# A change to a kernel

A Trainium2 kernel in Tile for eight cores. Each change is traced through the code before it is run; then its result is given, and at the end why.

## The inputs

From the reference program:

~~~python
D_MODEL = 1024
BATCH = 1
SEQ = 128
DEPTH = 1
DEC_BATCH = 1
DEC_SEQ = 256
PAST_LEN = 128
GRID_W = 64
FOURIER_WIDTH = D_MODEL
N_FOURIER_GROUPS = 8
FOURIER_GROUP_DIM = FOURIER_WIDTH // N_FOURIER_GROUPS
N_RET_HEADS = D_MODEL // 256
RET_HEAD_DIM = 128
RET_WIDTH = N_RET_HEADS * RET_HEAD_DIM
CHUNK = 128
IN_WIDTH = FOURIER_WIDTH + 4 * RET_WIDTH + 2 * D_MODEL
N_EXPERTS = 64
N_EXPERT_GROUPS = 8
TOPK_GROUPS = 4
TOP_K = 8
EXPERT_DIM = 256
SHARED_DIM = 256
ROUTED_SCALE = 2.5
ROPE_BASE = 10000.0
EPS = 1e-6
kernel_name = 'hybrid_fnet_retention_moe_diffusion_step'
_drawn_inputs = setup_float32
def setup_float32(seed: int = 0) -> dict:
    key = jax.random.key(0)
    ks = jax.random.split(key, 32)
    f32 = jnp.float32
    n = lambda i, shape, s: jax.random.normal(ks[i], shape, f32) * s
    gam = 1.0 - 2.0 ** (-5.0 - jnp.arange(N_RET_HEADS, dtype=f32))
    decay0 = jnp.log(gam) - jnp.log1p(-gam)
    st_shape = (DEC_BATCH, DEPTH, N_RET_HEADS, RET_HEAD_DIM, RET_HEAD_DIM)
    return {
        'x_prompt': n(0, (BATCH, SEQ, D_MODEL), 1.0),
        'x_sample': n(1, (DEC_BATCH, DEC_SEQ, D_MODEL), 1.0),
        'state_ret_fwd': n(2, st_shape, 0.5),
        'state_ret_bwd': n(3, st_shape, 0.5),
        'c': n(4, (DEC_BATCH, D_MODEL), 1.0),
        'c_ctx': n(5, (D_MODEL,), 1.0),
        'w_ada': n(6, (DEPTH, D_MODEL, 6 * D_MODEL), 0.5 * D_MODEL ** -0.5),
        'b_ada': n(7, (DEPTH, 6 * D_MODEL), 0.02),
        'norm1_g': 1.0 + n(8, (DEPTH, D_MODEL), 0.01),
        'norm2_g': 1.0 + n(9, (DEPTH, D_MODEL), 0.01),
        'w_in': n(10, (DEPTH, D_MODEL, IN_WIDTH), D_MODEL ** -0.5),
        'ret_decay_fwd': decay0[None] + n(11, (DEPTH, N_RET_HEADS), 0.01),
        'ret_decay_bwd': decay0[None] + n(12, (DEPTH, N_RET_HEADS), 0.01),
        'ret_gn_g': 1.0 + n(13, (DEPTH, RET_WIDTH), 0.01),
        'w_four_out': n(14, (DEPTH, FOURIER_WIDTH, D_MODEL), FOURIER_WIDTH ** -0.5),
        'w_ret_out': n(15, (DEPTH, RET_WIDTH, D_MODEL), RET_WIDTH ** -0.5),
        'w_out': n(16, (DEPTH, D_MODEL, D_MODEL), D_MODEL ** -0.5),
        'w_router': n(17, (DEPTH, D_MODEL, N_EXPERTS), D_MODEL ** -0.5),
        'router_bias': n(18, (DEPTH, N_EXPERTS), 0.01),
        'w_exp_gate': n(19, (DEPTH, N_EXPERTS, D_MODEL, EXPERT_DIM), D_MODEL ** -0.5),
        'w_exp_up': n(20, (DEPTH, N_EXPERTS, D_MODEL, EXPERT_DIM), D_MODEL ** -0.5),
        'w_exp_down': n(21, (DEPTH, N_EXPERTS, EXPERT_DIM, D_MODEL), EXPERT_DIM ** -0.5),
        'w_shared_gate': n(22, (DEPTH, D_MODEL, SHARED_DIM), D_MODEL ** -0.5),
        'w_shared_up': n(23, (DEPTH, D_MODEL, SHARED_DIM), D_MODEL ** -0.5),
        'w_shared_down': n(24, (DEPTH, SHARED_DIM, D_MODEL), SHARED_DIM ** -0.5),
        'final_norm_g': 1.0 + n(25, (D_MODEL,), 0.01),
    }
def setup_float32(seed=0):
    import zlib
    import numpy as np
    out = dict(_drawn_inputs(seed))
    spreads = {}
    factors = {'state_ret_fwd': 5.785,
     'state_ret_bwd': 4.86,
     'norm1_g': 5.297,
     'norm2_g': 3.075,
     'ret_gn_g': 6.639,
     'final_norm_g': 5.604}
    for name, (base, spread) in spreads.items():
        noise = np.random.default_rng([zlib.crc32(name.encode()), seed]).standard_normal(out[name].shape)
        drawn = base * np.exp(spread * noise) if base else spread * noise
        out[name] = __import__('jax').numpy.asarray(drawn.astype(out[name].dtype))
    for name, factor in factors.items():
        out[name] = (out[name] * factor).astype(out[name].dtype)
    return out
def setup_inputs():
    return {k: jnp.asarray(v).astype(jnp.bfloat16) for k, v in setup_float32(0).items()}
~~~

## The kernel

This version passes the check below. Parts that the changes do not touch are left out, as marked.

~~~python
import numpy as np
import ml_dtypes
from concourse import mybir, bass
BF = mybir.dt.bfloat16
F32 = mybir.dt.float32
F32R = mybir.dt.float32r
AF = mybir.ActivationFunctionType
ALU = mybir.AluOpType
AX = mybir.AxisListType
PE8 = ("core_a", "core_b", "hbm")
PE4 = ("core_a", "core_b")
EPS = 1e-6
def input_shard_spec():
    return {
        "w_exp_gate": (None, PE8, None, None),
        "w_exp_up": (None, PE8, None, None),
        "w_exp_down": (None, PE8, None, None),
        "state_ret_fwd": (None, None, PE4, None, None),
        "state_ret_bwd": (None, None, PE4, None, None),
        "ret_decay_fwd": (None, PE4),
        "ret_decay_bwd": (None, PE4),
        "ret_gn_g": (None, PE4),
    }
def _bf(a):
    return np.ascontiguousarray(a.astype(np.float32).astype(ml_dtypes.bfloat16))
def _tables():
    nf = 32
    inv = 10000.0 ** (-np.arange(nf, dtype=np.float64) / nf)
    r = np.repeat(np.arange(4), 64).astype(np.float64)
    c = np.tile(np.arange(64), 4).astype(np.float64)
    ang = np.concatenate([r[:, None] * inv, r[:, None] * inv, c[:, None] * inv, c[:, None] * inv], -1)
    cosT, sinT = np.cos(ang).T, np.sin(ang).T
    rot = np.zeros((128, 128))
# ... lines 34 to 37 left out
    def dft(n):
        k = np.arange(n)
        a = 2 * np.pi * np.outer(k, k) / n
        return np.cos(a) / np.sqrt(n), np.sin(a) / np.sqrt(n)
    cd, sd = dft(128)
    c2, s2 = dft(256)
    ident = np.eye(128)
    center = np.eye(128) - 1.0 / 128
    t = np.concatenate([cd, sd, -sd, c2[0:128], -s2[0:128]], 1).astype(np.float32)
    hi = t.astype(ml_dtypes.bfloat16)
    lo = (t - hi.astype(np.float32)).astype(ml_dtypes.bfloat16)
    bf = np.ascontiguousarray(np.concatenate([_bf(ident), _bf(rot.T), _bf(center), hi, lo, _bf(np.triu(np.ones((128, 128))))], 1))
    f32 = np.ascontiguousarray(np.concatenate([cosT, sinT], 1).astype(np.float32))
    return bf, f32
def kernel(tc, ins, outs):
    nc = tc.nc
    G8 = [list(range(8))]
    V, S, T, P = nc.vector, nc.scalar, nc.tensor, nc.gpsimd
    pid = nc.partition_id()
# ... lines 57 to 61 left out
    es = ExitStack()
    sb = es.enter_context(tc.sbuf_pool(name="sb", bufs=1))
    es.enter_context(tc.manual_schedule(engines={mybir.EngineType.SP, mybir.EngineType.Pool}))
    es1 = ExitStack()
    p1 = es1.enter_context(tc.sbuf_pool(name="p1", bufs=1))
    EARLY = set("""idi zz cf win hTh hTl hfull0 hfull1 junk2 ei emx emn darg DT uh ul vec vec2 fh fl fsb s0 sgc
        qh kh ql kl rope_a0 rope_a1 rope_b0 rope_b1 qf kf vh vl sg gsg pTf pTh pTl crs of oh ol osq orr qw ktw ktwl iq rsB""".split())
    def tile(shape, dt, name):
        return (p1 if name in EARLY else sb).tile(shape, dt, name=name)
    vec = tile([73, 128], BF, "vec")
    vec2 = tile([16, 128], BF, "vec2")
    nc.scalar.dma_start(out=vec2[0:8, :], in_=ins["c"][0].rearrange("(a b) -> a b", b=128))
    nc.scalar.dma_start(out=vec2[8:16, :], in_=ins["c_ctx"].rearrange("(a b) -> a b", b=128))
    x_sb = p1.tile([128, 3, 1024], BF, name="x_sb", tag="x_sb")
    wada = ins["w_ada"][0].rearrange("(k p) n -> p k n", p=128)
    wa1 = sb.tile([128, 8, 256], BF, name="wa1", tag="wsd")
    nc.sync.dma_start(out=x_sb[:, 0, :], in_=ins["x_sample"][0][0:128, :])
    nc.sync.dma_start(out=wa1[:], in_=wada[:, :, bass.ds(pid * 256, 256)])
    nc.scalar.dma_start(out=x_sb[:, 1, :], in_=ins["x_sample"][0][128:256, :])
    nc.sync.dma_start(out=x_sb[:, 2, :], in_=ins["x_prompt"][0])
    cb = tile([128, bft.shape[1]], BF, "cb")
    idi = tile([128, 128], F32, "idi")
    P.iota(idi[:], [[1, 128]], base=0, channel_multiplier=-1, allow_small_or_imprecise_dtypes=True)
    ident_t = tile([128, 128], BF, "ident")
    V.tensor_scalar(ident_t[:], idi[:], 0.0, None, ALU.is_equal)
    ident = ident_t[:]
    m1a = tile([128, 8, 4], F32, "m1a")
    rx = tile([128, 8, 200], F32, "rx")
    blk = tc.collective(replica_groups=G8, shared_outs=[m1a[:], rx[:]], sems=2)
    cc = blk.__enter__()
    zt = tile([128, 128], BF, "zt")
    V.memset(zt[:], 0.0)
    zz = tile([128, 512], BF, "zz")
    V.memset(zz[:], 0.0)
    P.dma_start(out=vec[0:48, :], in_=ins["b_ada"][0].rearrange("(a b) -> a b", b=128))
    P.dma_start(out=vec[48:56, :], in_=ins["norm1_g"][0].rearrange("(a b) -> a b", b=128))
    P.dma_start(out=vec[72:73, :], in_=ins["ret_gn_g"][:, :])
    P.dma_start(out=vec[56:64, :], in_=ins["norm2_g"][0].rearrange("(a b) -> a b", b=128))
    P.dma_start(out=vec[64:72, :], in_=ins["final_norm_g"].rearrange("(a b) -> a b", b=128))
    win = tile([128, 8, 896], BF, "win")
    wi = ins["w_in"][0].rearrange("(k p) n -> p k n", p=128)
    def load_qkvg(j):
        nc.sync.dma_start(out=win[:, :, j * 128:(j + 1) * 128], in_=wi[:, :, bass.ds(1024 + 512 * j + hid_ * 128, 128)])
    dec = tile([128, 2], BF, "dec")
    P.dma_start(out=dec[:, 0:1], in_=ins["ret_decay_fwd"][:, :].broadcast_to([128, 1]))
    P.dma_start(out=dec[:, 1:2], in_=ins["ret_decay_bwd"][:, :].broadcast_to([128, 1]))
    cf = tile([128, f32t.shape[1]], F32, "cf")
    s0 = tile([128, 2, 128], BF, "s0")
    xo = tile([48, 1024], BF, "xo")
    wa2 = sb.tile([128, 8, 512], BF, name="wa2", tag="wsg")
# ... lines 112 to 115 left out
    rbias = tile([48, 64], BF, "rbias")
    nc.sync.dma_start(out=win[:, :, 512:640], in_=wi[:, :, bass.ds(pid * 128, 128)])
    def load_mid():
        load_qkvg(0)
        load_qkvg(1)
        nc.sync.dma_start(out=cb[:, 128:], in_=bft_d[:, 128:])
        load_qkvg(2)
        load_qkvg(3)
        nc.sync.dma_start(out=cf[:], in_=f32_d[:, :])
        nc.sync.dma_start(out=s0[:, 0, :], in_=ins["state_ret_fwd"][0, 0, 0])
        nc.sync.dma_start(out=s0[:, 1, :], in_=ins["state_ret_bwd"][0, 0, 0])
        nc.sync.dma_start(out=win[:, :, 640:896], in_=wi[:, :, bass.ds(3072 + pid * 256, 256)])
        nc.sync.dma_start(out=wa2[:], in_=wada[:, :, bass.ds(2048 + pid * 512, 512)])
        nc.sync.dma_start(out=xo[0:32, :], in_=ins["x_sample"][0][bass.ds(pid * 32, 32), :])
        nc.sync.dma_start(out=xo[32:48, :], in_=ins["x_prompt"][0][bass.ds(pid * 16, 16), :])
        nc.sync.dma_start(out=wfo[:], in_=ins["w_four_out"][0].rearrange("(k p) n -> p k n", p=128))
        nc.sync.dma_start(out=wro[:], in_=ins["w_ret_out"][0].rearrange("(k p) n -> p k n", p=128))
        nc.sync.dma_start(out=wout[:], in_=ins["w_out"][0].rearrange("(k p) n -> p k n", p=128))
        nc.sync.dma_start(out=wrt[:], in_=ins["w_router"][0].rearrange("(k p) n -> p k n", p=128))
        nc.sync.dma_start(out=rbias[:], in_=ins["router_bias"][:, :].broadcast_to([48, 64]))
    weg, wed = [], []
    def alloc_experts(pool, es_):
        for e in es_:
            weg.append(pool.tile([128, 8, 512], BF, name=f"weg{e}"))
            wed.append(pool.tile([128, 2, 1024], BF, name=f"wed{e}"))
    def load_expert(e):
        g, d = weg[e], wed[e]
        nc.sync.dma_start(out=g[:, :, 0:256], in_=ins["w_exp_gate"][0, e].rearrange("(k p) n -> p k n", p=128))
        nc.sync.dma_start(out=g[:, :, 256:512], in_=ins["w_exp_up"][0, e].rearrange("(k p) n -> p k n", p=128))
        nc.sync.dma_start(out=d[:], in_=ins["w_exp_down"][0, e].rearrange("(k p) n -> p k n", p=128))
    def hold(e):
        for t_ in (weg[e][0:1, 0, 0:1], weg[e][0:1, 0, 256:257], wed[e][0:1, 0, 0:1]):
            P.memset(t_, 0.0)
    NPRE = 2
    alloc_experts(sb, range(NPRE))
    o = 0
    def nxt(n):
        nonlocal o
        r = cb[:, o:o + n]
        o += n
        return r
    _, rotT, center = [nxt(128) for _ in range(3)]
    TB = []
    for _ in range(2):
        cdsd, msd, c2a, ms2a = nxt(256), nxt(128), nxt(256), nxt(256)
        TB.append(dict(cdsd=cdsd, cd=cdsd[:, 0:128], msd=msd, ce=c2a[:, 0:256:2], co=c2a[:, 1:256:2], se=ms2a[:, 0:256:2], so=ms2a[:, 1:256:2]))
    tri = nxt(128)
    cosT, sinT = cf[:, 0:256], cf[:, 256:512]
    def const(val, dt, name):
        t = tile([128, 128], dt, name)
        V.memset(t[:].bitcast(F32) if dt == F32R else t[:], val)
        return t
    onesf = const(1.0, F32, "onesf")
    def split(hi, lo, src):
        S.copy(hi, src)
        V.tensor_tensor(lo, src, hi, ALU.subtract)
    mhalf = sb.tile([128, 3], F32, name="mhalf")
    P.memset(mhalf[:], -0.5)
    def diag_bcast(out, rs, n, w):
        for t in range(n):
            dg = diagt[0:w, t, 0:w]
            V.tensor_scalar(dg, ident[0:w, 0:w], rs[:, t:t + 1], None, ALU.mult)
            T.matmul(out[:, t * w:(t + 1) * w], onesf[0:w, :], dg, start=True, stop=True)
    diagt = sb.tile([128, 3, 128], F32, name="diagt")
    onec = sb.tile([128, 2], F32R, name="onec")
    V.memset(onec[:].bitcast(F32), 1.0)
    with tc.psum_pool(name="ps1", bufs=1) as ps:
        def pt(shape, dt, tag, bufs):
            return ps.tile(shape, dt, name=tag, tag=tag, bufs=bufs)
        def mod_mm(wt, nt, name, tag):
            mp = pt([128, nt, 2, 2], F32, tag, 1)
            for j in range(nt):
                for k in range(8):
                    T.matmul(mp[:, j], wt[:, k, j * 128:(j + 1) * 128], scTk[:, k], start=(k == 0), stop=(k == 7))
            mlo = tile([128, nt, 2], F32, name + "lo")
            V.tensor_copy(mlo[:], mp[:, :, 1])
            m = tile([128, nt * 2], F32, name)
            V.tensor_tensor(m[:].rearrange("p (t c) -> p t c", c=2), mp[:, :, 0], mlo[:], ALU.add)
            return m
        vT = tile([128, 96], F32, "vT")
# ... lines 196 to 202 left out
        junk3 = p1.tile([128, 1024], BF, name="junk3")
        xT = p1.tile([128, 8, 384], BF, name="xT")
        def xtrans(t):
            xp = pt([128, 8, 128], BF, ("b0", "b1", "b2")[t], 1)
            for d in range(8):
                T.transpose(xp[:, d, :], x_sb[:, t, d * 128:(d + 1) * 128], ident)
            return lambda: S.copy(xT[:, :, t * 128:(t + 1) * 128], xp[:])
        with tc.manual_schedule(engines={mybir.EngineType.PE, mybir.EngineType.DVE, mybir.EngineType.Activation}):
            warm = pt([128, 512], F32, "a0", 1)
            def heat(n, rhs):
                for i in range(n):
                    T.matmul(warm[:, 0:rhs.shape[-1]], zz[:, 0:128], rhs, start=True, stop=True)
# ... lines 215 to 230 left out
            P.memset(win[0:1, 0, 0:1], 0.0)
            cc.wait_inc(cc.sems[0], inc, acquire=[m1a[:]])
            load_mid()
            V.scalar_tensor_tensor(junk2[:, 0:512], x_sb[:, 2, 0:512], 1.0, x_sb[:, 2, 0:512], ALU.mult, ALU.mult, accum_out=ss[:, 2:3])
# ... lines 235 to 254 left out
            def xnorm(d):
                xns[d] = p1.tile([128, 384], F32, name="xn", bufs=3)
                V.tensor_tensor(xns[d][:], xT[:, d, :], rsB[:], ALU.mult)
# ... lines 258 to 262 left out
            for d in range(8):
                hf = p1.tile([128, 384], F32, name="hf", bufs=3)
# ... lines 265 to 270 left out
            dx = sb.tile([128, 2], F32, name="dx")
            V.tensor_copy(dx[:], dec[:])
            dab = sb.tile([128, 2], F32, name="dab")
# ... lines 274 to 277 left out
            lg = sb.tile([128, 2], F32, name="lg")
# ... lines 279 to 289 left out
            DT = tile([128, 512], F32, "DT")
# ... lines 291 to 302 left out
        pay = p1.tile([128, 8, 200], F32, name="pay", tag="x_sb")
        lateb = p1.tile([128, 12, 512], BF, name="lateb")
        def late(a, n, dt):
            v = lateb[:, a:a + n, :].rearrange("p a b -> p (a b)")
            return (v.bitcast(F32) if dt == F32 else v).rearrange("p (t c) -> p t c", t=3)
        def shard(ap384, item, fn):
            fn(pay[:, :, item * 48:item * 48 + 32], ap384[:, 0:256].rearrange("p (s j) -> p s j", s=8))
            fn(pay[:, :, item * 48 + 32:item * 48 + 48], ap384[:, 256:384].rearrange("p (s j) -> p s j", s=8))
        def bank(tag, shape=(128, 384), dt=F32):
            return ps.tile(list(shape), dt, name=tag, tag=tag)
        def proj_step(pp, col, d):
            for h in range(2):
                T.matmul(pp[:], win[:, d, col:col + 128], hT[h][:, d, :], start=(d == 0 and h == 0), stop=(d == 7 and h == 1))
        def mm3(out, lhs, rhs, start=True, stop=True):
            T.matmul(out, lhs[0], rhs[0], start=start, stop=False)
            T.matmul(out, lhs[0], rhs[1], start=False, stop=False)
            T.matmul(out, lhs[1], rhs[0], start=False, stop=stop)
        def tb(n):
            return (TB[0][n], TB[1][n])
        def sl(hl, *ix):
            return (hl[0][ix], hl[1][ix])
        A_ = slice(None)
        with tc.manual_schedule(engines={mybir.EngineType.PE}):
# ... lines 326 to 406 left out
            of = tile([128, 384], F32, "of")
# ... lines 408 to 458 left out
        inc = cc.remote_dma_broadcast_einops(rx[:], pay[:], remote_sem=cc.sems[1], rearrange="R p S f -> S p R f")
# ... lines 460 to 464 left out
        hold(1)
        cc.wait_inc(cc.sems[1], inc, acquire=[rx[:]])
        blk.__exit__(None, None, None)
        nc.sync.dma_start(out=wsg[:, :, 0:256], in_=ins["w_shared_gate"][0].rearrange("(k p) n -> p k n", p=128))
# ... lines 469 to 472 left out
        es1.close()
        p3 = es.enter_context(tc.sbuf_pool(name="p3", bufs=1, reuse_waits="tile"))
        alloc_experts(p3, range(NPRE, 8))
        SHARE = dict(ya="hg", ra="wsg", hgm="wfo", yta="wout", ST="rx", wrx="wro", rps="xoT", yx="wsd", x2="mg", x2q="mg2", x1q="mg2", u="mg", rr="h2T", ub="fx", y="hp", h2f="g1e", yT="h2T", sh_o="sh2e")
        def tile(shape, dt, name):
            if name in SHARE:
                pool = sb if SHARE[name] in ("wfo", "wout", "wsg", "wsd", "wro", "rx") else p3
                return pool.tile(shape, dt, name=name, tag=SHARE[name])
            return p3.tile(shape, dt, name=name)
# ... lines 482 to 484 left out
        blk = tc.collective(replica_groups=G8, shared_outs=[hg[:], cwg[:], sta[:]], sems=3)
        cc = blk.__enter__()
        P2E = {mybir.EngineType.PE, mybir.EngineType.DVE, mybir.EngineType.Activation}
# ... lines 488 to 494 left out
        HF = [slice(0, 4), slice(4, 8)]
# ... lines 496 to 506 left out
        V.tensor_scalar(modT[:, 16:24, :], modT[:, 16:24, :], 0.5, None, ALU.mult)
        def expand(name, src, g=None):
            t = tile([128, 8, 48], F32, name)
            for c, (a, b) in enumerate(((0, 32), (32, 48))):
                s_ = src[:, :, c:c + 1].broadcast_to([128, 8, b - a])
                if g is None:
                    P.tensor_copy(t[:, :, a:b], s_)
                else:
                    V.scalar_tensor_tensor(t[:, :, a:b], s_, 1.0, g.unsqueeze(2).broadcast_to([128, 8, b - a]), ALU.add, ALU.mult)
            return t
        g1e = expand("g1e", modT[:, 16:24, :])
        sh2e = expand("sh2e", modT[:, 24:32, :])
        A2e = expand("A2e", modT[:, 32:40, :], g=vT[:, 56:64])
        g2e = expand("g2e", modT[:, 40:48, :])
        for d in range(8):
            for h in range(2):
# ... lines 523 to 529 left out
        def ri(a):
            return a.rearrange("p (r i) j -> p r i j", i=2)
        mg = tile([128, 8, 48], F32, "mg")
        mg2 = tile([128, 8, 48], F32, "mg2")
        mgb = tile([128, 2, 8, 48], BF, "mgb")
        V.scalar_tensor_tensor(ri(mg2[:]), gv[:, 4:8], 1.0, ri(ro[:]), ALU.add, ALU.mult)
        for h in range(2):
            V.scalar_tensor_tensor(ri(mg[:, HF[h]]), gv[:, 2 * h:2 * h + 2], 1.0, ri(fos[h][:]), ALU.add, ALU.mult)
            V.tensor_tensor(mg[:, HF[h]], mg[:, HF[h]], mg2[:, HF[h]], ALU.add)
            split(mgb[:, 0, HF[h]], mgb[:, 1, HF[h]], mg[:, HF[h]])
        for h in range(2):
            for k in range(4):
# ... lines 542 to 559 left out
        for h in range(2):
            V.tensor_tensor(x1[:, HF[h]], mxs[h][:], g1e[:, HF[h]], ALU.mult)
            V.tensor_tensor(x1[:, HF[h]], x1[:, HF[h]], xoT[:, HF[h]], ALU.add)
            S.activation(x1q[:, HF[h]], x1[:, HF[h]], AF.Square)
            V.tensor_tensor(u[:, HF[h]], x1[:, HF[h]], A2e[:, HF[h]], ALU.mult)
            S.copy(ub[:, 0, HF[h]], u[:, HF[h]])
        for h in range(2):
            V.tensor_tensor(ub[:, 1, HF[h]], u[:, HF[h]], ub[:, 0, HF[h]], ALU.subtract)
        S.copy(srb[:], srp[:])
        wrx = tile([128, 4, 1024], BF, "wrx")
        sh2t = wrx[0:48, 3, :]
        vp = pt([48, 2], F32, "b0", 1)
        lgp = pt([48, 64], F32, "a1", 1)
# ... lines 573 to 577 left out
        for d in range(8):
            T.transpose(htp[:, d * 128:(d + 1) * 128], shb[:, 0, d, :], ident)
        for d in range(4, 8):
            T.matmul(vp[:], x1q[:, d, :], onec[:], start=False, stop=(d == 7))
        for h, d in [(0, d) for d in range(4, 8)] + [(1, d) for d in range(8)]:
            T.matmul(lgp[:], ub[:, h, d, :], wrt[:, d, :], start=False, stop=(h == 1 and d == 7))
        S.copy(sh2t[:, 0:512], htp[:, 0:512])
        utp = pt([48, 1024], BF, "a3", 1)
        for d in range(8):
            T.transpose(utp[:, d * 128:(d + 1) * 128], ub[:, 0, d, :], ident)
        r2 = sb.tile([48, 1], F32, name="r2")
        V.tensor_scalar(r2[:], vp[:, 0:1], 1.0 / 1024, EPS, ALU.mult, ALU.add)
        P.tensor_tensor(r2[:], r2[:], mhalf[0:48, 0:1], ALU.pow)
        V.tensor_copy(sh2t[:, 512:1024], htp[:, 512:1024])
        rp = pt([128, 48], F32, "a0", 1)
        sc = tile([48, 64], F32, "sc")
        V.scalar_tensor_tensor(sc[:], lgp[:], r2[:, 0:1], srb[:], ALU.mult, ALU.add)
        diag_bcast(rp, r2, 1, 48)
        S.activation(sc[:], sc[:], AF.Tanh, scale=0.5)
        hp = tile([48, 1024], BF, "hp")
        for a in (0, 512):
            S.activation(hp[:, a:a + 512], utp[:, a:a + 512], AF.Copy, scale=r2[:, 0:1])
            P.tensor_tensor(hp[:, a:a + 512], hp[:, a:a + 512], sh2t[:, a:a + 512], ALU.add)
        tok = "R (b j) f -> S (R j) b f"
        inc_h = cc.remote_dma_broadcast_einops(hg[:], hp[:], remote_sem=cc.sems[0], repeat=tok, sizes=dict(b=3, j=16))
        rps = tile([128, 8, 48], F32, "rps")[:, 0, :]
        S.copy(rps, rp[:])
        h2f = tile([128, 8, 48], F32, "h2f")
        h2T = tile([128, 8, 48], BF, "h2T")
        V.tensor_scalar(sc[:], sc[:], 0.5, 0.5, ALU.mult, ALU.add)
        bi = tile([48, 64], F32, "bi")
        V.tensor_tensor(bi[:], sc[:], rbias[:], ALU.add)
        m8 = tile([48, 8, 8], F32, "m8")
        for g in range(8):
            V.max(m8[:, g, :], bi[:, g * 8:(g + 1) * 8])
        gs = tile([48, 8], F32, "gs")
        V.tensor_tensor(gs[:], m8[:, :, 0], m8[:, :, 1], ALU.add)
        gm8 = tile([48, 8], F32, "gm8")
        V.max(gm8[:], gs[:])
        V.tensor_scalar(gs[:], gs[:], gm8[:, 3:4], -1e30, ALU.is_lt, ALU.mult)
        V.tensor_tensor(bi[:].rearrange("p (g e) -> p g e", g=8), bi[:].rearrange("p (g e) -> p g e", g=8), gs[:].unsqueeze(2).broadcast_to([48, 8, 8]), ALU.add)
        t8 = tile([48, 8], F32, "t8")
        V.max(t8[:], bi[:])
# ... lines 621 to 625 left out
        V.tensor_scalar(hpc[:], cw[:], cs[:], 2.5, ALU.mult, ALU.mult)
        inc_c = cc.remote_dma_broadcast_einops(cwg[:], hpc[:], remote_sem=cc.sems[1], repeat=tok, sizes=dict(b=3, j=16))
        P.tensor_tensor(h2f[:], u[:], rps.unsqueeze(1).broadcast_to([128, 8, 48]), ALU.mult)
        P.tensor_tensor(h2T[:], h2f[:], sh2e[:], ALU.add)
        cc.wait_inc(cc.sems[0], inc_h, acquire=[hg[:]])
        for e in range(2, 8):
            hold(e)
        cc.wait_inc(cc.sems[1], inc_c, acquire=[cwg[:]])
        for e in range(2, 8):
            load_expert(e)
        inc_s = cc.remote_dma_broadcast_einops(sta[:], st[:], remote_sem=cc.sems[2], repeat="R p f -> S p R f")
        cc.wait_inc(cc.sems[2], inc_s, acquire=[sta[:]])
        blk.__exit__(None, None, None)
        for j in range(2):
            nc.sync.dma_start(out=outs[2 + j][0, 0].rearrange("h p e -> p h e"), in_=sta[:, 0:8:2, j * 128:(j + 1) * 128])
        p2s.__exit__(None, None, None)
    C = 80
    C2 = 32
    NS = 8 * C
    NB = NS // 128
# ... lines 646 to 653 left out
    yta = tile([128, 8192], BF, "yta")
    mo = hgm[:, 5120:8192].rearrange("p (h s d j) -> p h s d j", h=2, s=8, d=4)
    accA = yta[:, 5120:8192].rearrange("p (d t) -> p d t", d=8)
    ysb = [wrx[:, i] for i in range(4)]
    ST = tile([128, NB, 384], BF, "ST")
    Smx = tile([128, 3 * NS], BF, "Smx")
# ... lines 660 to 665 left out
    with tc.psum_pool(name="ps3", bufs=1) as ps, tc.manual_schedule(engines={mybir.EngineType.PE, mybir.EngineType.DVE, mybir.EngineType.Activation}):
        def pt(shape, dt, tag, bufs):
            return ps.tile(shape, dt, name=tag, tag=tag, bufs=bufs)
        V.tensor_copy(ownb[:], cwg[:, :, bass.ds(V.partition_id() * 8, 8)])
        V.tensor_scalar(msk[:], ownb[:], 0.0, None, ALU.is_gt)
        P.memset(yta[:, 5120:8192], 0.0)
        tot = pt([1, 8], F32, "sc", 2)
        for b in range(3):
            T.matmul(tot[:], onesb[:, 0:1], msk[:, b, :], start=(b == 0), stop=(b == 2))
        cum = pt([128, 3, 8], F32, "ga", 2)
        for b in range(3):
            for b2 in range(b):
                T.matmul(cum[:, b, :], onesb[:], msk[:, b2, :], start=(b2 == 0), stop=False)
            T.matmul(cum[:, b, :], tri, msk[:, b, :], start=(b == 0), stop=True)
        V.tensor_reduce(mxc[:], tot[:], AX.X, ALU.max)
        V.tensor_scalar(cnt[:], mxc[:], float(C2 - 1 - C), 0.0, ALU.add, ALU.max)
        V.tensor_tensor(pos[:], cum[:], msk[:], ALU.mult)
        V.tensor_copy(posb[:], pos[:])
        shp = pt([128, 4, 48], F32, "y0", 1)
        for f in range(4):
            for d in range(8):
                T.matmul(shp[:, f, :], wsg[:, d, f * 128:(f + 1) * 128], h2T[:, d, :], start=(d == 0), stop=(d == 7))
        shs = tile([128, 2, 48], F32, "shs")
        S.activation(shs[:], shp[:, 0:2, :], AF.Silu)
        shh = tile([128, 2, 48], BF, "shh")
        V.tensor_tensor(shh[:], shs[:], shp[:, 2:4, :], ALU.mult)
        sho = pt([128, 8, 48], F32, "y1", 1)
        def shared_down():
            for d in range(8):
                for f in range(2):
                    T.matmul(sho[:, d, :], wsd[:, f, d * 128:(d + 1) * 128], shh[:, f, :], start=(f == 0), stop=(f == 1))
        sh_o = tile([128, 8, 48], F32, "sh_o")
        def shared_out():
            V.tensor_tensor(sh_o[:], sho[:], g2e[:], ALU.mult)
            P.tensor_tensor(sh_o[:], sh_o[:], x1[:], ALU.add)
        def extra_round():
            NS2 = 8 * C2
            xg = hgm[:, 0:8 * NS2].rearrange("p (d c) -> p d c", d=8)
            Se = yta[:, 512:512 + 3 * NS2].rearrange("p (b s) -> p b s", b=3)
            We = yta[:, 1536:1536 + 3 * NS2].rearrange("p (b s) -> p b s", b=3)
            V.tensor_copy(posb[:], pos2[:])
            bc = [128, 3, 8, C2]
            Se4, We4 = [a.rearrange("p b (e c) -> p b e c", e=8) for a in (Se, We)]
            V.tensor_tensor(Se4, iotaC[:, 0:C2].unsqueeze(1).unsqueeze(1).broadcast_to(bc), posb[:].unsqueeze(3).broadcast_to(bc), ALU.is_equal)
            V.tensor_tensor(We4, Se4, ownb[:].unsqueeze(3).broadcast_to(bc), ALU.mult)
            for d in range(8):
                gp = pt([128, NS2], F32, "ga", 2)
                for b in range(3):
                    T.matmul(gp[:], hg[:, b, d * 128:(d + 1) * 128], Se[:, b, :], start=(b == 0), stop=(b == 2))
                S.copy(xg[:, d, :], gp[:])
            for k in range(2):
                tp = pt([128, 3, 128], BF, "sc", 2)
                for b in range(3):
                    T.transpose(tp[:, b, :], We[:, b, k * 128:(k + 1) * 128], ident)
                V.tensor_copy(ST[:, k, :], tp[:].rearrange("p b t -> p (b t)"))
            hxs = [yta[0:32, 3072 + 256 * i:3328 + 256 * i] for i in range(2)]
            hTs = [yta[:, 3584 + 2 * C2 * i:3584 + 2 * C2 * (i + 1)].rearrange("p (f c) -> p f c", f=2) for i in range(2)]
            def up(e):
                gu = pt([32, 512], F32, "gu", 2)
                for d in range(8):
                    T.matmul(gu[:], xg[:, d, e * C2:(e + 1) * C2], weg[e][:, d, :], start=(d == 0), stop=(d == 7))
                hx = hxs[e % 2]
                S.activation(hx, gu[:, 0:256], AF.Silu)
                V.tensor_tensor(hx, hx, gu[:, 256:512], ALU.mult)
            def dn(e):
                hx, hT_ = hxs[e % 2], hTs[e % 2]
                tp = pt([128, 2, C2], BF, "sc", 2)
                for f in range(2):
                    T.transpose(tp[:, f, :], hx[:, f * 128:(f + 1) * 128], ident[0:32, 0:32])
                V.tensor_copy(hT_, tp[:])
                for q in range(2):
                    yq = pt([32, 512], F32, f"y{q}", 1)
                    for f in range(2):
                        T.matmul(yq[:], hT_[:, f, :], wed[e][:, f, q * 512:(q + 1) * 512], start=(f == 0), stop=(f == 1))
                    (S.copy, V.tensor_copy)[q](ysb[e // 4][(e % 4) * 32:(e % 4 + 1) * 32, q * 512:(q + 1) * 512], yq[:])
            up(0)
            for e in range(8):
                if e < 7:
                    up(e + 1)
                dn(e)
            for d in range(8):
                sp = pt([128, 384], F32, "ga", 2)
                for k in range(2):
                    T.matmul(sp[:], ysb[k][:, d * 128:(d + 1) * 128], ST[:, k, :], start=(k == 0), stop=(k == 1))
                V.tensor_tensor(accA[:, d, :], sp[:], accA[:, d, :], ALU.add)
        more = nc.values_load(cnt[0:1, 0:1], min_val=0, max_val=384) // C2
        with tc.If(more > 0):
            V.tensor_scalar(pos2[:], pos[:], float(C), None, ALU.subtract)
            with tc.For_i(0, more):
                extra_round()
                V.tensor_scalar(pos2[:], pos2[:], float(C2), None, ALU.subtract)
            V.tensor_copy(posb[:], pos[:])
        shared_down()
        yx = tile([128, 2, 1024], BF, "yx")
        ysb.append(yx[:, 0])
        ra = tile([128, 2, 8, 192], BF, "ra")
        ya = tile([128, 3, 1024], BF, "ya")
        blk = tc.collective(replica_groups=G8, shared_outs=[ra[:], ya[:]], sems=3)
        cc = blk.__enter__()
        def moe_round():
            NS = 8 * C
            NB = NS // 128
            hgat = hgm[:, 0:8 * NS].rearrange("p (d c) -> p d c", d=8)
            ytr = yta[:, 0:8 * NS].rearrange("p (d c) -> p d c", d=8)
            Sf = Smx[:, 0:3 * NS].rearrange("p (b s) -> p b s", b=3)
            Sw = Swx[:, 0:3 * NS].rearrange("p (b s) -> p b s", b=3)
            def gather(e0, e1):
                n = (e1 - e0) * C
                def one(d):
                    gp = pt([128, 4 * C], F32, "ga", 2)
                    for b in range(3):
                        T.matmul(gp[:, 0:n], hg[:, b, d * 128:(d + 1) * 128], Sf[:, b, e0 * C:e1 * C], start=(b == 0), stop=(b == 2))
                    S.copy(hgat[:, d, e0 * C:e1 * C], gp[:, 0:n])
                return [lambda d=d: one(d) for d in range(8)]
            def weighted(e0, e1):
                V.tensor_tensor(Sw_[:, :, e0:e1], Sm[:, :, e0:e1], spread(ownb[:], e0, e1), ALU.mult)
            def transpose_sel(k):
                tp = pt([128, 3, 128], BF, "sc", 2)
                for b in range(3):
                    T.transpose(tp[:, b, :], Sw[:, b, k * 128:(k + 1) * 128], ident)
                V.tensor_copy(ST[:, k, :], tp[:].rearrange("p b t -> p (b t)"))
            hids = {}
            def gate_up(e):
                gu = []
                def one(m):
                    if m == 0:
                        gu.append(pt([128, 4, C], F32, "gu", 2))
                    g_ = gu[0]
                    for d in range(8):
                        T.matmul(g_[:, m, :], weg[e][:, d, m * 128:(m + 1) * 128], hgat[:, d, e * C:(e + 1) * C], start=(d == 0), stop=(d == 7))
                    if m == 3:
                        s1 = p3.tile([128, 2, C], BF, name="s1", bufs=2)
                        S.activation(s1[:], g_[:, 0:2, :], AF.Silu)
                        hid = p3.tile([128, 2, C], BF, name="hid", bufs=2)
                        V.tensor_tensor(hid[:], s1[:], g_[:, 2:4, :], ALU.mult)
                        hids[e] = hid
                return [lambda m=m: one(m) for m in range(4)]
            def down(e):
                def one(q):
                    yp = pt([128, 4, C], F32, f"y{q}", 1)
                    for dd in range(4):
                        d = q * 4 + dd
                        for f in range(2):
                            T.matmul(yp[:, dd, :], wed[e][:, f, d * 128:(d + 1) * 128], hids[e][:, f, :], start=(f == 0), stop=(f == 1))
                    (S.copy, V.tensor_copy)[q](ytr[:, q * 4:q * 4 + 4, e * C:(e + 1) * C], yp[:])
                return [lambda q=q: one(q) for q in range(2)]
            def slots(k):
                tp = pt([128, 1024], BF, "sc", 2)
                for d in range(8):
                    T.transpose(tp[:, d * 128:(d + 1) * 128], ytr[:, d, k * 128:(k + 1) * 128], ident)
                S.copy(ysb[k][:, 0:512], tp[:, 0:512])
                V.tensor_copy(ysb[k][:, 512:1024], tp[:, 512:1024])
            def sc_mm(sp, ks, d, start, stop):
                for k in ks:
                    T.matmul(sp[:], ysb[k][:, d * 128:(d + 1) * 128], ST[:, k, :], start=(start and k == ks[0]), stop=(stop and k == ks[-1]))
            def view(a):
                return a.rearrange("p (b s j) -> p b s j", b=3, s=8)
            def mod_(d):
                return mo[:, d // 4, :, d % 4, :].rearrange("p s (b j) -> p b s j", b=3)
            def scatter_first(ks):
                def one(d):
                    sp = pt([128, 384], F32, "ga", 2)
                    sc_mm(sp, ks, d, True, True)
                    V.tensor_tensor(accA[:, d, :], sp[:], accA[:, d, :], ALU.add)
                return [lambda d=d: one(d) for d in range(8)]
            def run(*lists):
                n = max(len(l) for l in lists)
                done = [0] * len(lists)
                for i in range(n):
                    for x, l in enumerate(lists):
                        while done[x] < len(l) * (i + 1) // n:
                            l[done[x]]()
                            done[x] += 1
            ts = [lambda k=k: transpose_sel(k) for k in range(NB)]
            sl_ = [lambda k=k: slots(k) for k in range(NB)]
            run(gather(0, 4))
            shared_out()
            weighted(0, 4)
            weighted(4, 8)
            run(gate_up(0) + gate_up(1), gather(4, 8))
            run(down(0))
            run(gate_up(2), ts[0:2])
            run(down(1))
            run(gate_up(3), [ts[2], sl_[0]])
            run(down(2))
            run(gate_up(4), ts[3:5])
            run(down(3))
            run(gate_up(5), [sl_[1]])
            run(down(4))
            sl_[2]()
            run(gate_up(6) + down(5) + gate_up(7) + down(6), scatter_first([0, 1, 2]))
            sl_[3]()
            run(down(7))
            sps = {}
            def open_(d):
                sps[d] = pt([128, 384], F32, ("ga", "ga", "gu", "gu")[d % 4], 2)
                sc_mm(sps[d], [3], d, True, False)
            for d in range(4):
                open_(d)
            sl_[4]()
            for d in range(8):
                if d >= 4:
                    open_(d)
                sc_mm(sps[d], [4], d, False, True)
                if d in (1, 5):
                    tm = hgm[:, d * 384:(d + 1) * 384]
                    S.copy(tm, sps[d][:])
                    P.tensor_tensor(mod_(d), view(tm), view(accA[:, d, :]), ALU.add)
                else:
                    V.tensor_tensor(mod_(d), view(sps[d][:]), view(accA[:, d, :]), ALU.add)
        Sm = Smx[:].rearrange("p (b e c) -> p b e c", b=3, e=8)
        Sw_ = Swx[:].rearrange("p (b e c) -> p b e c", b=3, e=8)
        def spread(a, e0, e1):
            return a[:, :, e0:e1].unsqueeze(3).broadcast_to([128, 3, e1 - e0, C])
        for e0 in (0, 4):
            V.tensor_tensor(Sm[:, :, e0:e0 + 4], iotaC[:].unsqueeze(1).unsqueeze(1).broadcast_to([128, 3, 4, C]), spread(posb[:], e0, e0 + 4), ALU.is_equal)
        moe_round()
    with tc.psum_pool(name="ps4", bufs=1) as ps:
        incs = [cc.remote_dma_broadcast_einops(ra[:, h], mo[:, h].rearrange("p s d j -> p s (d j)"), remote_sem=cc.sems[h], rearrange="R p S f -> S p R f") for h in range(2)]
        x2 = tile([128, 8, 48], F32, "x2")
        x2q = tile([128, 8, 48], F32R, "x2q")
        yT = tile([128, 8, 48], BF, "yT")
        vp = ps.tile([48, 2], F32, name="vp")
        yps = [ps.tile([48, 512], BF, name=f"yp{h}") for h in range(2)]
        hot = ps.tile([128, 384], F32, name="hot")
        for i in range(8):
            T.matmul(hot[:], ident, ST[:, 0, :], start=True, stop=True)
        for h in range(2):
            cc.wait_inc(cc.sems[h], incs[h], acquire=[ra[:, h]])
            rp = ps.tile([128, 192], F32, name=f"rp{h}")
            for r in range(8):
                T.matmul(rp[:], ident, ra[:, h, r, :], start=(r == 0), stop=(r == 7))
            dd = slice(h * 4, h * 4 + 4)
            V.tensor_tensor(x2[:, dd], rp[:].rearrange("p (d j) -> p d j", d=4), g2e[:, dd], ALU.mult)
            V.tensor_tensor(x2[:, dd], x2[:, dd], sh_o[:, dd], ALU.add)
            S.activation(x2q[:, dd], x2[:, dd], AF.Square)
            for d in range(h * 4, h * 4 + 4):
                T.matmul(vp[:], x2q[:, d, :], onec[:], start=(d == 0), stop=(d == 7))
        for h in range(2):
            dd = slice(h * 4, h * 4 + 4)
            V.tensor_tensor(yT[:, dd], x2[:, dd], vT[:, 64 + 4 * h:68 + 4 * h].unsqueeze(2).broadcast_to([128, 4, 48]), ALU.mult)
            for d in range(h * 4, h * 4 + 4):
                T.transpose(yps[h][:, d % 4 * 128:(d % 4 + 1) * 128], yT[:, d, :], ident)
        r3 = sb.tile([48, 1], F32, name="r3")
        V.tensor_scalar(r3[:], vp[:, 0:1], 1.0 / 1024, EPS, ALU.mult, ALU.add)
        P.tensor_tensor(r3[:], r3[:], mhalf[0:48, 0:1], ALU.pow)
        y = tile([48, 1024], BF, "y")
        S.activation(y[:, 0:512], yps[0][:], AF.Copy, scale=r3[:, 0:1])
        V.tensor_scalar(y[:, 512:1024], yps[1][:], r3[:, 0:1], None, ALU.mult)
        inc = cc.remote_dma_broadcast_einops(ya[:], y[:], remote_sem=cc.sems[2], repeat=tok, sizes=dict(b=3, j=16))
        cc.wait_inc(cc.sems[2], inc, acquire=[ya[:]])
        blk.__exit__(None, None, None)
    o1 = outs[1][0].rearrange("(s b j) d -> b s j d", s=8, b=2)
    nc.sync.dma_start(out=o1[0], in_=ya[:, 0])
    nc.scalar.dma_start(out=o1[1], in_=ya[:, 1])
    nc.sync.dma_start(out=outs[0][0], in_=ya[:, 2])
    es.close()
~~~

## The check

Each version is built for the chip and then run in the instruction-level simulator with its race detector on. The run must end, and the outputs must be finite and agree with the reference within bounds. A version can fail by a data race, a semaphore race, a deadlock, NaN or inf, wrong values, a read of memory that it has not written, or a refusal by the build. The simulator fills memory that was never written with NaN and refuses most reads of bytes that still belong to an earlier tile. Tile gives a tile its slot at its first write; tiles of one tag take their slots in the order in which the code first writes them, while other ready work may be reordered; a deadlock over slots is found when the kernel is built.

## Change 1, to the kernel above

~~~diff
--- before.py
+++ after.py
@@ -78,7 +78,7 @@
     nc.sync.dma_start(out=x_sb[:, 0, :], in_=ins["x_sample"][0][0:128, :])
     nc.sync.dma_start(out=wa1[:], in_=wada[:, :, bass.ds(pid * 256, 256)])
     nc.scalar.dma_start(out=x_sb[:, 1, :], in_=ins["x_sample"][0][128:256, :])
-    nc.sync.dma_start(out=x_sb[:, 2, :], in_=ins["x_prompt"][0])
+    nc.scalar.dma_start(out=x_sb[:, 2, :], in_=ins["x_prompt"][0])
     cb = tile([128, bft.shape[1]], BF, "cb")
     idi = tile([128, 128], F32, "idi")
     P.iota(idi[:], [[1, 128]], base=0, channel_multiplier=-1, allow_small_or_imprecise_dtypes=True)
@@ -595,9 +595,9 @@
         diag_bcast(rp, r2, 1, 48)
         S.activation(sc[:], sc[:], AF.Tanh, scale=0.5)
         hp = tile([48, 1024], BF, "hp")
-        for a in (0, 512):
-            S.activation(hp[:, a:a + 512], utp[:, a:a + 512], AF.Copy, scale=r2[:, 0:1])
-            P.tensor_tensor(hp[:, a:a + 512], hp[:, a:a + 512], sh2t[:, a:a + 512], ALU.add)
+        V.scalar_tensor_tensor(hp[:, 0:512], utp[:, 0:512], r2[:, 0:1], sh2t[:, 0:512], ALU.mult, ALU.add)
+        S.activation(hp[:, 512:1024], utp[:, 512:1024], AF.Copy, scale=r2[:, 0:1])
+        P.tensor_tensor(hp[:, 512:1024], hp[:, 512:1024], sh2t[:, 512:1024], ALU.add)
         tok = "R (b j) f -> S (R j) b f"
         inc_h = cc.remote_dma_broadcast_einops(hg[:], hp[:], remote_sem=cc.sems[0], repeat=tok, sizes=dict(b=3, j=16))
         rps = tile([128, 8, 48], F32, "rps")[:, 0, :]
@@ -688,7 +688,6 @@
         shs = tile([128, 2, 48], F32, "shs")
         S.activation(shs[:], shp[:, 0:2, :], AF.Silu)
         shh = tile([128, 2, 48], BF, "shh")
-        V.tensor_tensor(shh[:], shs[:], shp[:, 2:4, :], ALU.mult)
         sho = pt([128, 8, 48], F32, "y1", 1)
         def shared_down():
             for d in range(8):
@@ -734,7 +733,7 @@
                     T.transpose(tp[:, f, :], hx[:, f * 128:(f + 1) * 128], ident[0:32, 0:32])
                 V.tensor_copy(hT_, tp[:])
                 for q in range(2):
-                    yq = pt([32, 512], F32, f"y{q}", 1)
+                    yq = pt([32, 512], F32, "ga", 2)
                     for f in range(2):
                         T.matmul(yq[:], hT_[:, f, :], wed[e][:, f, q * 512:(q + 1) * 512], start=(f == 0), stop=(f == 1))
                     (S.copy, V.tensor_copy)[q](ysb[e // 4][(e % 4) * 32:(e % 4 + 1) * 32, q * 512:(q + 1) * 512], yq[:])
@@ -755,13 +754,17 @@
                 extra_round()
                 V.tensor_scalar(pos2[:], pos2[:], float(C2), None, ALU.subtract)
             V.tensor_copy(posb[:], pos[:])
-        shared_down()
-        yx = tile([128, 2, 1024], BF, "yx")
-        ysb.append(yx[:, 0])
-        ra = tile([128, 2, 8, 192], BF, "ra")
-        ya = tile([128, 3, 1024], BF, "ya")
-        blk = tc.collective(replica_groups=G8, shared_outs=[ra[:], ya[:]], sems=3)
-        cc = blk.__enter__()
+        b3 = {}
+        def open_block():
+            yx = tile([128, 2, 1024], BF, "yx")
+            ysb.append(yx[:, 0])
+            b3["ra"] = tile([128, 2, 8, 192], BF, "ra")
+            b3["ya"] = tile([128, 2, 3, 512], BF, "ya")
+            b3["blk"] = tc.collective(replica_groups=G8, shared_outs=[b3["ra"][:], b3["ya"][:]], sems=4)
+            b3["cc"] = b3["blk"].__enter__()
+        def send(h):
+            return b3["cc"].remote_dma_broadcast_einops(b3["ra"][:, h], mo[:, h].rearrange("p s d j -> p s (d j)"), remote_sem=b3["cc"].sems[h], rearrange="R p S f -> S p R f")
+        incs = []
         def moe_round():
             NS = 8 * C
             NB = NS // 128
@@ -839,9 +842,11 @@
             ts = [lambda k=k: transpose_sel(k) for k in range(NB)]
             sl_ = [lambda k=k: slots(k) for k in range(NB)]
             run(gather(0, 4))
+            shared_down()
             shared_out()
             weighted(0, 4)
             weighted(4, 8)
+            open_block()
             run(gate_up(0) + gate_up(1), gather(4, 8))
             run(down(0))
             run(gate_up(2), ts[0:2])
@@ -873,50 +878,55 @@
                     P.tensor_tensor(mod_(d), view(tm), view(accA[:, d, :]), ALU.add)
                 else:
                     V.tensor_tensor(mod_(d), view(sps[d][:]), view(accA[:, d, :]), ALU.add)
+                if d % 4 == 3:
+                    incs.append(send(d // 4))
         Sm = Smx[:].rearrange("p (b e c) -> p b e c", b=3, e=8)
         Sw_ = Swx[:].rearrange("p (b e c) -> p b e c", b=3, e=8)
         def spread(a, e0, e1):
             return a[:, :, e0:e1].unsqueeze(3).broadcast_to([128, 3, e1 - e0, C])
         for e0 in (0, 4):
+            if e0:
+                V.tensor_tensor(shh[:], shs[:], shp[:, 2:4, :], ALU.mult)
             V.tensor_tensor(Sm[:, :, e0:e0 + 4], iotaC[:].unsqueeze(1).unsqueeze(1).broadcast_to([128, 3, 4, C]), spread(posb[:], e0, e0 + 4), ALU.is_equal)
         moe_round()
-    with tc.psum_pool(name="ps4", bufs=1) as ps:
-        incs = [cc.remote_dma_broadcast_einops(ra[:, h], mo[:, h].rearrange("p s d j -> p s (d j)"), remote_sem=cc.sems[h], rearrange="R p S f -> S p R f") for h in range(2)]
+    cc, ra, ya = b3["cc"], b3["ra"], b3["ya"]
+    with tc.psum_pool(name="ps4", bufs=1) as ps, tc.manual_schedule(engines=P2E):
         x2 = tile([128, 8, 48], F32, "x2")
         x2q = tile([128, 8, 48], F32R, "x2q")
         yT = tile([128, 8, 48], BF, "yT")
         vp = ps.tile([48, 2], F32, name="vp")
         yps = [ps.tile([48, 512], BF, name=f"yp{h}") for h in range(2)]
         hot = ps.tile([128, 384], F32, name="hot")
-        for i in range(8):
+        for i in range(5):
             T.matmul(hot[:], ident, ST[:, 0, :], start=True, stop=True)
         for h in range(2):
             cc.wait_inc(cc.sems[h], incs[h], acquire=[ra[:, h]])
             rp = ps.tile([128, 192], F32, name=f"rp{h}")
             for r in range(8):
                 T.matmul(rp[:], ident, ra[:, h, r, :], start=(r == 0), stop=(r == 7))
-            dd = slice(h * 4, h * 4 + 4)
-            V.tensor_tensor(x2[:, dd], rp[:].rearrange("p (d j) -> p d j", d=4), g2e[:, dd], ALU.mult)
-            V.tensor_tensor(x2[:, dd], x2[:, dd], sh_o[:, dd], ALU.add)
-            S.activation(x2q[:, dd], x2[:, dd], AF.Square)
+            V.tensor_tensor(x2[:, HF[h]], rp[:].rearrange("p (d j) -> p d j", d=4), g2e[:, HF[h]], ALU.mult)
+            V.tensor_tensor(x2[:, HF[h]], x2[:, HF[h]], sh_o[:, HF[h]], ALU.add)
+            S.activation(x2q[:, HF[h]], x2[:, HF[h]], AF.Square)
+        for h in range(2):
+            V.tensor_tensor(yT[:, HF[h]], x2[:, HF[h]], vT[:, 64 + 4 * h:68 + 4 * h].unsqueeze(2).broadcast_to([128, 4, 48]), ALU.mult)
             for d in range(h * 4, h * 4 + 4):
                 T.matmul(vp[:], x2q[:, d, :], onec[:], start=(d == 0), stop=(d == 7))
-        for h in range(2):
-            dd = slice(h * 4, h * 4 + 4)
-            V.tensor_tensor(yT[:, dd], x2[:, dd], vT[:, 64 + 4 * h:68 + 4 * h].unsqueeze(2).broadcast_to([128, 4, 48]), ALU.mult)
-            for d in range(h * 4, h * 4 + 4):
-                T.transpose(yps[h][:, d % 4 * 128:(d % 4 + 1) * 128], yT[:, d, :], ident)
+        for d in range(8):
+            T.transpose(yps[d // 4][:, d % 4 * 128:(d % 4 + 1) * 128], yT[:, d, :], ident)
         r3 = sb.tile([48, 1], F32, name="r3")
         V.tensor_scalar(r3[:], vp[:, 0:1], 1.0 / 1024, EPS, ALU.mult, ALU.add)
         P.tensor_tensor(r3[:], r3[:], mhalf[0:48, 0:1], ALU.pow)
         y = tile([48, 1024], BF, "y")
-        S.activation(y[:, 0:512], yps[0][:], AF.Copy, scale=r3[:, 0:1])
-        V.tensor_scalar(y[:, 512:1024], yps[1][:], r3[:, 0:1], None, ALU.mult)
-        inc = cc.remote_dma_broadcast_einops(ya[:], y[:], remote_sem=cc.sems[2], repeat=tok, sizes=dict(b=3, j=16))
-        cc.wait_inc(cc.sems[2], inc, acquire=[ya[:]])
-        blk.__exit__(None, None, None)
+        V.tensor_scalar(y[:, 0:512], yps[0][:], r3[:, 0:1], None, ALU.mult)
+        S.activation(y[:, 512:1024], yps[1][:], AF.Copy, scale=r3[:, 0:1])
+        inc = [cc.remote_dma_broadcast_einops(ya[:, h], y[:, h * 512:(h + 1) * 512], remote_sem=cc.sems[2 + h], repeat=tok, sizes=dict(b=3, j=16)) for h in range(2)]
+        for h in range(2):
+            cc.wait_inc(cc.sems[2 + h], inc[h], acquire=[ya[:, h]])
+        b3["blk"].__exit__(None, None, None)
     o1 = outs[1][0].rearrange("(s b j) d -> b s j d", s=8, b=2)
-    nc.sync.dma_start(out=o1[0], in_=ya[:, 0])
-    nc.scalar.dma_start(out=o1[1], in_=ya[:, 1])
-    nc.sync.dma_start(out=outs[0][0], in_=ya[:, 2])
+    for h in range(2):
+        hs = slice(h * 512, h * 512 + 512)
+        nc.sync.dma_start(out=o1[0][:, :, hs], in_=ya[:, h, 0])
+        nc.scalar.dma_start(out=o1[1][:, :, hs], in_=ya[:, h, 1])
+        (nc.sync, nc.scalar)[h].dma_start(out=outs[0][0][:, hs], in_=ya[:, h, 2])
     es.close()
~~~

### Trace

1. The hunks, in order.
- `x_sb[:, 2, :]` loads on the ACT queue instead of SP.
- `hp[:, 0:512]` becomes one `V.scalar_tensor_tensor` from `utp` (PSUM), `r2`, `sh2t`; `hp[:, 512:1024]` keeps ACT then Pool.
- The `shh` multiply leaves its place before `tc.If`; it returns inside the `for e0` loop at `e0 == 4`.
- `yq` in `extra_round` moves from tags y0/y1 to "ga".
- `yx`, `ra`, `ya` and the block move into `open_block()`, with 4 semaphores; `ya` is `[128, 2, 3, 512]`.
- `shared_down()` moves after `run(gather(0, 4))`.
- `send(h)` runs at d = 3 and d = 7 of the last loop.
- ps4 gets `manual_schedule(engines=P2E)`, 5 `hot` matmuls, regrouped `vp`/`yT`/transposes, swapped engines for `y`, two `ya` sends, six output DMAs.

2. `x_sb` load. The bytes and source are unchanged; only the issuing queue differs. The skill's DMA page says different queues give no order, but readers such as `T.transpose(xp[:, d, :], x_sb[:, t, ...])` and the DVE square wait by tile dependency. No line relies on SP order for these bytes.

3. `hp`. Is the new DVE operand set legal? `utp` is the only PSUM tensor input; the Trainium skill's PSUM page forbids two. `sh2t` is SBUF at partition 0, `r2[:, 0:1]` is an F32 `[48, 1]` scalar, and the output is SBUF bf16. `sh2t[:, 0:512]` is written by `S.copy(sh2t[:, 0:512], htp[:, 0:512])`, earlier. The DVE order is: `sh2t` second half, `sc`, the diagonal in `diag_bcast`, then this. It waits for PE transposes and Pool `pow`, both traced earlier and neither behind it. The value utp·r2+sh2t is as before with one rounding less. Columns 512 to 1023 get ACT, then Pool; the whole `hp` is covered before `inc_h`.

4. `shh`: who writes it before its reader? After the If, the loop takes e0 = 0 (only `Sm`) and then e0 = 4, where `V.tensor_tensor(shh[:], shs[:], shp[:, 2:4, :], ...)` runs. `moe_round()` follows, and `shared_down()` reads `shh` inside it. The write precedes the read; `shp` is the one PSUM input.

5. Does `shp` survive the extra round? It sits in "y0" with one buffer and is now read after the loop. The old `yq` used y0 and y1, and would have needed that slot inside the loop while `shp` was still unread. The new line `yq = pt([32, 512], F32, "ga", 2)` removes that user. The next y0 user is `yp` in `down(0)`, traced after the `shh` multiply. `sho` in "y1" is first written by `shared_down`, read by `shared_out`, and the next y1 user is again `down(0)`. That suspicion is gone.

6. "ga" ring within one extra iteration: 8 `gp`, 16 `yq`, 8 `sp`, through two slots. For e = 0, yq0 takes the slot of gp6 and yq1 that of gp7, both released by `S.copy(xg[...])`. For e = 3, yq0 waits for e = 2's yq0, whose reader is `S.copy`; yq1 waits for the `V.tensor_copy`. For e = 7, then sp at d = 0 waits for yq0 of e = 7. Can ACT be stuck ahead of such a copy? Its order is silu(e+1) and then copy(e); silu(e+1) needs `gu`, whose PE matmuls precede dn(e). No cycle. A `[32, 512]` fp32 tile is 2048 bytes, exactly a bank, and ps3 holds ga 2, sc 2, gu 2, y0, y1 = 8 banks.

7. `open_block` slots. `yx` uses "wsd", read by `shared_down()`, which is issued before `open_block()`; `yx` is first written by `slots(4)`. `ra` uses "wsg", last read by the `shp` matmuls before the If. `ya` uses "hg", and `gather(4, 8)` reads `hg` after the `tile()` call. Does that read a lost slot? The slot is taken at first write, not at the `tile()` call. Every core's `y` needs `ra` contributions from all eight cores, and each core's sends follow its own gather, so no peer can write `ya` before every gather is over. In size, 2·3·512 equals 3·1024, so the slot does not grow. The builder's internal placement of readiness signals is not printed; what is visible is that Pool's operations before `open_block` do not depend on anything after it.

8. `ysb.append(yx[:, 0])` now happens in `open_block()`, before `slots(4)` and `sc_mm(sps[d], [4], d, False, True)` use `ysb[4]`. `extra_round` uses only `ysb[0]` and `ysb[1]`. The names resolve: `open_block`, `send` and `incs` are bound before `moe_round()` is called.

9. Early `send(0)`. At d = 3, have all four columns of `mo[:, 0]` been written? d = 0, 2, 3 are DVE writes and d = 1 is a Pool add, all traced before `if d % 4 == 3`. Then d = 4 to 7 write `mo[:, 1]`. In `hgm`, half 0 is 5120 to 6655 and half 1 is 6656 to 8191, so the DMA read of half 0 overlaps no later write. The d = 5 temporary is `hgm[:, 1920:2304]`, also elsewhere. `hgat` ends at 5120.

10. Does the send stall anything in a circle? If Pool holds at send(0), its later work is the d = 5 add and send(1). PE's `sps` slots for d = 5 are released by `S.copy(tm, ...)` on ACT, and for the others by DVE; none needs Pool. Peers free `ra` from their `shp` matmuls, long past. Each half has its own semaphore (0 and 1), and the waits use `incs[h]` in the same order.

11. ps4 under program order. Banks: vp, yp0, yp1, hot, rp0, rp1 = 6. PE: 5 hot, 8 rp0, 8 rp1, 8 vp, 8 transposes. DVE: x2 h0 (two), x2 h1 (two), yT h0, yT h1, r3, y low half. ACT: x2q h0, x2q h1, y high half. PE's rp1 waits on semaphore 1 only, which depends on send(1), already issued. vp for d = 0 needs x2q h0; the transposes need yT, issued on DVE after x2; r3 needs vp; Pool `pow` needs r3 and follows the `ra` waits. Every edge points backward.

12. `vp` keeps one group: start at d = 0, stop at d = 7, in its own bank, with no other `start` there. `HF[h]` is slice(0, 4) and slice(4, 8), the same as the removed `dd`. `yps[d // 4]` at column d % 4: d = 0 gives yp0 0:128, d = 5 gives yp1 128:256, d = 7 gives yp1 384:512. DVE reads yp0 and ACT yp1, in different banks.

13. `ya` sends. `y[:, h*512:...]` is `[48, 512]`; `tok` turns it into 128 × 3 × 512, which matches `ya[:, h]`. Semaphores 2 and 3 fit `sems=4`, and each has one increment source and one wait. `wait_inc` acquires each half before the block exits.

14. Outputs. `o1[0][:, :, hs]` is 8·16·512 = 65536 elements, and `ya[:, h, 0]` is 128·512 = 65536. The SBUF side keeps partition in dim 0 and the DRAM side carries the strides, as the DMA page asks. b = 0, 1 go to the sample rows and index 2 to `outs[0]`; h = 0 and h = 1 cover columns 0:512 and 512:1024, so every byte is written once.

15. Weighing. No fault came out. The riskiest accesses are `shp` read across the extra-round loop, closed by `yq = pt([32, 512], F32, "ga", 2)`, and the early send of `mo[:, 0]`, closed by the disjoint halves of `hgm`. What remains is the unprinted builder behaviour of a block opened mid-round. The forecast is a pass.

Verdict before the run: it passes the check (chance of passing: 86 in 100).

### Result

The version passed the check.

## Why change 1 passed

A near version deadlocked:

~~~text
concourse.bass_interp.DeadlockException: Deadlock detected!
Tile y0_1557 (needed by I-1444, BassTileConditionalBlock from kernel.py::751) is waiting for a slot of tag 'y0' (without tag= or offset=, a tile's tag is its name) of pool 'ps3' (bufs=1); all of that tag's slots are held by y0_1392.
If the tiles on a line above must be live at the same time, raise bufs= for their tag or give some of them another tag.
Core 0, ins I-1749, InstTensorTensor from kernel.py::890 deadlocked waiting for instruction I-1748, InstTensorCopy from kernel.py::756 to complete in instruction I-1749
[cut]
~~~

From that version to this one:

~~~diff
--- before.py
+++ after.py
@@ -734,5 +734,5 @@
                 V.tensor_copy(hT_, tp[:])
                 for q in range(2):
-                    yq = pt([32, 512], F32, f"y{q}", 1)
+                    yq = pt([32, 512], F32, "ga", 2)
                     for f in range(2):
                         T.matmul(yq[:], hT_[:, f, :], wed[e][:, f, q * 512:(q + 1) * 512], start=(f == 0), stop=(f == 1))
~~~

The easiest place to break was `shp`. It is written into tag "y0" (`shp = pt([128, 4, 48], F32, "y0", 1)`) before `with tc.If(more > 0):`, but the multiply that last reads it, `V.tensor_tensor(shh[:], shs[:], shp[:, 2:4, :], ALU.mult)`, now stands after the If, in the `e0 == 4` pass. The slot stays held across the whole conditional.

The near version still allocated `yq` from `f"y{q}"` inside `extra_round`. Its message says so: the conditional block needs `y0_1557` while `y0_1392` holds the only slot; `shp` is the only "y0" tile that the code takes in ps3 ahead of that block. I-1749 is an InstTensorTensor, likely the first `Sm` comparison, which reads `posb`. It waits for the InstTensorCopy I-1748, likely `V.tensor_copy(posb[:], pos[:])` inside that conditional. DVE is manually scheduled and the `shh` multiply comes after that comparison, so the slot could not be freed before the block that wanted it.

`yq = pt([32, 512], F32, "ga", 2)` removes the demand. The two "ga" slots turn over inside the round through copies on ACT and copies and adds on DVE. The rule comes from the message: a tag's slot must be free before the unit that needs it starts. The kernel before the change read `shp` ahead of the If.

The trace in hindsight. The forecast was right. Step 5 decided it: it named `shp`, its late reader, and the line that takes `yq` off the slot, and the near version's message confirms that hold.

Step 10: "released by `S.copy(tm, ...)` on ACT, and for the others by DVE" omits d = 1, since `if d in (1, 5)` sends both to ACT; no slot needs Pool either way.

Step 11: "follows the `ra` waits" holds for Pool only through `r3`. By default `cc.wait_inc` executes nothing and holds no engine; it is PE's reads of `ra` that wait for the counts.

Step 13: "each has one increment source and one wait" is wrong: all eight cores send to each semaphore, every sender adding to it.

Step 7 left the collective block's readiness signals open. The pass settles that opening it mid-round works in the simulator; the chip is not run.

To carry over. When the last read of a PSUM tile moves past a conditional block on an engine that is manually scheduled, check whether anything inside that block allocates from the same tag with too few buffers, since the block then waits for a slot freed only after it.
